# A change to a kernel

A Trainium2 kernel in raw Bass. Each change is traced through the code before it is run; then its result is given, and at the end why.

## The inputs

From the reference program:

~~~python
D_MODEL = 1024
BATCH = 1
SEQ = 256
DEPTH = 2
CTX_LEN = 256
GRID_W = 64
RET_HEADS = 4
RET_DK = 128
RET_DV = 128
RET_W = RET_HEADS * RET_DV
RET_CHUNK = 128
NA_HEADS = 8
NA_DH = 64
NA_W = NA_HEADS * NA_DH
NA_WIN_ROWS = 8
NA_WIN_COLS = 16
NA_ROW_BLOCK = 8
GQA_HEADS = 8
GQA_KV_HEADS = 2
GQA_DH = 64
GQA_W = GQA_HEADS * GQA_DH
GQA_KV_W = GQA_KV_HEADS * GQA_DH
Q_BLOCK = 128
ROPE_THETA = 10000.0
EPS = 1e-6
N_BRANCH = 3
IN_SPLITS = (RET_W, RET_W, RET_W, RET_W, NA_W, NA_W, NA_W, NA_W, GQA_W, GQA_KV_W, GQA_KV_W, GQA_W, N_BRANCH * D_MODEL)
IN_COLS = 4 * RET_W + 4 * NA_W + 2 * GQA_W + 2 * GQA_KV_W + N_BRANCH * D_MODEL
N_MIXERS = 2
N_A = (DEPTH + 1) // 2
N_B = DEPTH // 2
D_FF = 2816
LRU_WIDTH = D_MODEL
LRU_HEADS = 16
LRU_HEAD_DIM = LRU_WIDTH // LRU_HEADS
LRU_C = 8.0
CONV_WIDTH = 4
SG_WIDTH = D_MODEL
SG_HEADS = 8
SG_HEAD_DIM = SG_WIDTH // SG_HEADS
CHUNK = 128
NORM_EPS = 1e-6
_drawn_inputs = setup_inputs
def setup_inputs(seed=0):
    out = dict(first_inputs(seed))
    for name, value in second_inputs(seed + 1).items():
        if name != "x":
            out[name + "_2"] = value
    return out
def setup_inputs(seed=0):
    import zlib
    import numpy as np
    out = dict(_drawn_inputs(seed))
    spreads = {}
    factors = {'norm_w': 2.894,
     'ret_gn_w': 5.487,
     'na_rpb': 8.0,
     'q_norm_w': 8.0,
     'k_norm_w': 8.0,
     'rec_gate_a_b_2': 60.81,
     'rec_gate_x_b_2': 32.919,
     'sg_v_norm_2': 3.601}
    for name, (base, spread) in spreads.items():
        noise = np.random.default_rng([zlib.crc32(name.encode()), seed]).standard_normal(out[name].shape)
        drawn = base * np.exp(spread * noise) if base else spread * noise
        out[name] = jnp.asarray(drawn.astype(out[name].dtype))
    for name, factor in factors.items():
        out[name] = (out[name] * factor).astype(out[name].dtype)
    return out
~~~

## The kernel

This version passes the check below. Parts that the changes do not touch are left out, as marked.

~~~python
from contextlib import ExitStack
import numpy as np
import concourse.bass as bass
from concourse import mybir
F32 = mybir.dt.float32
F32R = mybir.dt.float32r
ALU = mybir.AluOpType
ACT = mybir.ActivationFunctionType
AX_X = mybir.AxisListType.X
P = 128
D = 1024
KC = D // P
SEQ = 256
BOTH = 2 * SEQ
DEPTH = 2
GRID_W = 64
# ... lines 17 to 20 left out
DH = 64
# ... lines 22 to 24 left out
EPS = 1e-6
RAW = 6
SPLIT = 3
AHEAD = 2
IN_AT = dict(zip(
    "rq rk rv rg nq nk nv ng gq gk gv gg mg".split(),
    np.cumsum([0, 512, 512, 512, 512, 512, 512, 512, 512, 512, 128, 128, 512]).tolist(),
))
# ... lines 33 to 56 stand in the diff
                out += [("mg", layer, 2 * q), ("mg", layer, 2 * q + 1), ("w_ret_o", layer, q)]
# ... lines 58 to 60 left out
    for layer in range(DEPTH):
# ... lines 62 to 74 left out
NT = len(TILES)
# ... lines 76 to 84 left out
        cols = slice(P * n, P * n + P)
        if kind == "ada":
            out[t] = a["ada_w"][layer][P * which[1]:P * which[1] + P, D * n:D * n + D]
        elif kind in ("gq", "gg"):
            out[t] = column_tile(a["w_in"][layer], IN_AT[kind] + GQA_COLS[n])
        elif kind in IN_AT:
# ... lines 91 to 93 left out
        elif kind in ("w_na_o", "w_ret_o"):
# ... lines 95 to 97 left out
        elif kind in ("ffn_g", "ffn_u"):
# ... lines 99 to 125 left out
def lay_out_params(a):
    rows = {
# ... lines 128 to 136 left out
        "rec_gate_x_b": by_partition(a["rec_gate_x_b_2"].reshape(1, -1)),
# ... lines 138 to 150 stand in the diff
    pos = np.where(((p % DH) < 32)[:, None], (t // GRID_W)[None], (t % GRID_W)[None]).astype(np.float32)
    ang = (pos * freqs[p % 16][:, None]).astype(np.float32)
    sign = np.where(p % 32 < 16, -1.0, 1.0)[:, None]
# ... lines 154 to 162 stand in the diff
    return np.concatenate([rows[n].astype(np.float32) for n, _ in CONSTS], axis=1)
def lay_out_bias(rpb):
    pad = np.pad(rpb, ((0, 0), (0, 0), (0, 0), (GRID_W - 16, GRID_W - 16)))
    shifted = np.stack([pad[..., GRID_W - 1 - q:2 * GRID_W - 1 - q] for q in range(GRID_W)], axis=3)
    by_row = np.stack([shifted[:, :, 5 - r:11 - r] for r in range(2)], axis=2)
# ... lines 168 to 180 stand in the diff
        self.br, self.branch, self.c, self.cols = br, branch, c, cols
        self.dc, self.evac, self.f, self.first_half = dc, evac, f, first_half
        self.g, self.gate, self.h, self.half_n = g, gate, h, half_n
        self.hp, self.j, self.job, self.k = hp, j, job, k
        self.key_at, self.keys, self.layer, self.live = key_at, keys, layer, live
        self.m, self.m_n, self.mixer, self.norm = m, m_n, mixer, norm
        self.o_use, self.outs, self.part, self.s_use = o_use, outs, part, s_use
        self.slot, self.sq, self.src, self.t = slot, sq, src, t
        self.t_use, self.t_uses, self.tile, self.turn = t_use, t_uses, tile, turn
        self.u, self.up, self.what = u, up, what
class Schedule:
    def __init__(self):
        self.steps = []
        self.counts = {}
        self.uses = {}
        self.tile = 0
        self.half = 0
        self.background = []
        self.due = []
        self.section = None
        self.bn = 0
    def count(self, kind):
        n = self.counts.get(kind, 0)
        self.counts[kind] = n + 1
        return n
    def use(self, bank):
        n = self.uses.get(bank, 0)
        self.uses[bank] = n + 1
        return n
    def add(self, kind, **fields):
        step = Step(kind=kind, n=self.count(kind), **fields)
        self.steps.append(step)
        return step
# ... lines 214 to 216 left out
    def fill(self, slots=1):
# ... lines 218 to 223 left out
    def later(self, parts, add_step):
        self.due.append([parts, add_step])
# ... lines 226 to 233 left out
    def product(self, what, src, n, blocks=KC, parts=(3, 3, 2), **fields):
        kind = TILES[self.tile][0]
        assert kind == what, (kind, what, self.tile)
        first_half = blocks < KC and self.half == 0
        job = Step(kind="job", n=self.use("G"), tile=self.tile, src=src, cols=n, blocks=blocks, what=what,
                   first_half=first_half, half_n=self.count("half") if first_half else None, **fields)
        base = 0 if blocks == KC else 4 * self.half
        if base == 0:
            self.split_ahead(self.tile)
        at = 0
# ... lines 244 to 253 left out
def schedule_layer(s, layer, h_norm):
    live = BOTH if layer == 0 else SEQ
    blocks = live // P
    groups = []
    first = {"h": h_norm}
# ... lines 259 to 261 left out
        return s.product(what, n=n, **src())
# ... lines 263 to 265 left out
        job = proj(name, BOTH)
# ... lines 267 to 275 left out
        job = proj(name, live)
# ... lines 277 to 279 left out
        g.slot = g.n % 2
# ... lines 281 to 283 left out
        units = []
# ... lines 285 to 292 left out
        g.units = units
        g.last_unit = units[-1]
        def slot(i):
            def run():
                if i < len(units):
                    u = units[i]
                    u.s_use = s.use("S")
                    s.add("scores", u=u)
                if 0 <= i - 1 < len(units):
                    u = units[i - 1]
                    u.t_use = s.use("T")
                    s.add("turn_probs", u=u)
                if 0 <= i - 2 < len(units):
                    u = units[i - 2]
                    u.o_use = s.use("O")
                    s.add("values", u=u)
            return run
        slots = [slot(i) for i in range(len(units) + 2)]
# ... lines 311 to 315 left out
    def turn_out(g):
        g.out = s.add("turn_out", g=g, m=s.use("M"))
    def retention_units(g):
        def decay():
            g.decay = s.add("decay", g=g)
        def slot(j):
            def run():
                cols = live if j >= 2 else SEQ
                st = s.add("ret_scores", g=g, j=j, cols=cols, s_use=s.use("S"))
                g.last_scores = st
            return run
# ... lines 327 to 333 stand in the diff
        key("nk", g)
        value("nv", g)
        query("nq", g)
        gate("ng", g)
# ... lines 338 to 344 stand in the diff
            ada_tile(s, section, k)
        del ada[:count]
# ... lines 347 to 359 left out
    def merge(branch, q, last_out):
        br = ("na", "ret", "gqa").index(branch)
        mg = []
# ... lines 363 to 368 stand in the diff
            job = s.product(f"w_{branch}_o", n=live, src=f"o_{branch}", blocks=4, norm=None, parts=None,
                            outs=last_out)
            st = s.add("merge", job=job, dc=dc, br=br, gate=mg[i], cols=live,
                       add_n=s.count("add") if br else None, m_n=s.count("m") if br == 2 else None)
            merged["mg"][dc % 2] = st
    na = [g for g in groups if g.branch == "na"]
# ... lines 375 to 379 left out
    def norm_job(name, g, what, n):
# ... lines 381 to 388 stand in the diff
                g.k_rot = rot
            else:
# ... lines 391 to 397 stand in the diff
        norm_job("gq", g, "query", live)
# ... lines 399 to 409 left out
    norm = new_norm(s, live if layer == 0 else SEQ)
    for dc in range(KC):
        job = s.product("w_out", n=live, src="m", norm=None)
# ... lines 413 to 415 left out
        norm.cols = BOTH
    return norm
def ada_tile(s, section, k):
# ... lines 419 to 424 left out
    if k == KC - 1:
# ... lines 426 to 428 left out
        def turn():
            done.m = s.use("M")
# ... lines 431 to 437 stand in the diff
    norm.units.append(st)
# ... lines 439 to 444 left out
    split = norm.how == "ada"
    st = s.add("normed", norm=norm, k=k, f=s.count("f") if split or norm.how == "out" else None,
               h=s.count("h") if split else None, t_use=s.use("T") if norm.how == "out" else None)
    norm.chunks.append(st)
    return st
def build_schedule():
# ... lines 451 to 457 left out
    norm = new_norm(s, BOTH)
# ... lines 459 to 476 stand in the diff
        follow(s, norm, q, [None] * (2 * q) + ups)
    for layer in range(DEPTH):
        norm = schedule_ffn(s, norm, "h", ("mix_norm", layer))
# ... lines 480 to 492 stand in the diff
    ups = []
# ... lines 494 to 499 left out
def schedule_recurrent(s, norm, weight):
# ... lines 501 to 507 stand in the diff
    s.add("rec_gates", c=KC - 1, s_use=s.use("S"))
    for n in range(KC):
        job = s.product("rec_y", n=SEQ, src="h", norm=None)
# ... lines 511 to 526 left out
def schedule_spatial(s, norm, weight):
# ... lines 528 to 530 left out
    def mix(c):
        s.add("sg_mix", c=c, turn=turns[c], s_use=s.use("S"))
    vnorm = new_norm(s, SEQ, "v", ("sg_v_norm", 0))
# ... lines 534 to 547 stand in the diff
# ... lines 548 to 555 left out
    norm = new_norm(s, SEQ, "h", weight)
    ups = []
    for n in range(KC):
        job = s.product(what, n=SEQ, src="mix", norm=None, mixer=mixer)
# ... lines 560 to 567 left out
def block_kernel(nc, weights, params, consts, tokens, rpb, gate_a, gate_x, spatial, spatial_b, out):
# ... lines 569 to 571 left out
    with ctx:
        def sb(name, shape, dt=F32, stack=None):
            return (stack or ctx).enter_context(nc.sbuf_tensor(name, shape, dt))
        def sem(name):
            return ctx.enter_context(nc.semaphore(name))
# ... lines 577 to 586 left out
        ada = sb("ada", [P, DEPTH, 24, 2])
# ... lines 588 to 593 stand in the diff
        lam = sb("lam", [P, 3, KC])
        square = sb("square", [P, 2, BOTH])
# ... lines 596 to 600 left out
        def C_(name):
            at = CONST_AT[name]
            return con[:, at:at + dict(CONSTS)[name]]
# ... lines 604 to 610 left out
        bias = hb("bias", [P, 2, 2, 6 * GRID_W])
# ... lines 612 to 624 left out
        head_rows = k_s
# ... lines 626 to 629 left out
        hb("reserved", [P, 8 * BOTH + 6 * BOTH + 12 * P + BOTH])
        half_tanh, head_sq = scaled[:, 0, :], scaled[:, 1, :]
        merge_tanh = hb("merge_tanh", [P, 2, BOTH])
        ada_rows = merge_tanh[0:4, :, :].rearrange("p a b -> p (a b)")
        work = hb("work", [P, 4, BOTH])
        probs, probs_t = work[:, 0:2, :], work[:, 2:4, :]
        abs_dif = hb("abs_dif", [P, 3 * P])
# ... lines 637 to 640 left out
# ... lines 641 to 646 stand in the diff
# ... lines 647 to 667 left out
        bank = [ctx.enter_context(nc.psum_tensor(f"bank{i}", [P, 512], F32)) for i in range(8)]
        G, S, T, O, M = bank[0:2], bank[2:4], bank[4:6], bank[6], bank[7]
# ... lines 670 to 678 left out
        m_full, m_free = sem("m_full"), sem("m_free")
# ... lines 680 to 686 stand in the diff
# ... lines 687 to 690 left out
# ... lines 691 to 697 stand in the diff
# ... lines 698 to 732 left out
        def rstd_of(norm):
            return scaled[:, 1, 0:SEQ] if norm.how == "v" else rstd[:, 0:norm.cols]
        def g_buf(g, which):
            if which == "q":
                return q_s[:, g.slot, :]
            if g.branch in ("gqa", "gqa_kv"):
                return k_g[:, :] if which == "k" else v_g[:, :, :]
            return k_s[:, g.slot, :] if which == "k" else v_s[:, g.slot, :, :]
# ... lines 741 to 773 left out
        def _(pool):
# ... lines 775 to 799 left out
            def ret_out_step(st):
                nb = st.g.blocks
                pool.wait_ge(bn_step, st.bn_at + 2 * nb + 1)
# ... lines 803 to 809 stand in the diff
# ... lines 810 to 814 left out
            def spatial_weights_step(st):
# ... lines 816 to 821 stand in the diff
                pool.wait_ge(squared, st.n + 1)
                n = st.blocks * st.norm.cols
                if st.add_n:
                    pool.wait_ge(sq_added, st.add_n)
                pool.tensor_tensor(sum_sq[:, 0:n], sum_sq[:, 0:n], square_of(st), ALU.add).then_inc(sq_added, 1)
# ... lines 827 to 833 stand in the diff
# ... lines 834 to 840 left out
            def mixer_parameters(st):
                if st.n % 2:
                    return
                pool.wait_ge(h_lo_ready, st.norm.chunks[KC - 1].h + 1)
                if st.n == 0:
                    pool.memset(gate_w[:, :, :, :], 0.0).then_inc(mix_zero, 1)
                    pool.wait_ge(mix_zero, 1)
                    for i, w in enumerate((gate_a, gate_x)):
                        halves = w.rearrange("(n two) i j -> two i n j", two=2)
                        for j in range(2):
                            at = slice(DH * j, DH * j + DH)
                            pool.dma_start(gate_w[at, i, :, at], halves[j]).then_inc(mix_landed, 16)
                else:
                    pool.dma_start(ws[:, :, :], spatial.rearrange("h p q -> p h q")).then_inc(mix_landed, 16)
                    rows = spatial_b.rearrange("h p -> (h p)").partition_broadcast(P)
                    pool.dma_start(ws_b[:, :, :].rearrange("p h q -> p (h q)"), rows).then_inc(mix_landed, 16)
# ... lines 857 to 860 left out
            def rec_root_step(st):
                pool.wait_ge(root_out, st.n + 1)
# ... lines 863 to 869 stand in the diff
                if st.kind == "scores" and st.u.bias:
# ... lines 871 to 874 left out
        def _(act):
# ... lines 876 to 898 left out
            def ada_rows_step(st):
                u = st.u
                if u.n:
                    act.wait_ge(m_full, last["section"].m + 1)
                last["section"] = u
                for j, use in enumerate(u.t_uses):
                    if j == 0:
                        act.wait_ge(t_full, use + 1)
                    else:
                        act.wait_ge(tile_used, u.tile + 1)
                    nc.scalar.activation(ada_rows[:, 512 * j:512 * j + 512], T[use % 2][0:4, :], ACT.Copy)\
                        .then_inc(t_free[use % 2], 1)
            def split(t, r, t_static=None):
                base = 0 if r is None else r * RAW
                act.wait_ge(raw_landed[t % RAW], 16 * (t // RAW + 1) if r is None else r * 16 + 16 * (t // RAW + 1))
                if t >= SPLIT:
                    act.wait_ge(tile_used, base + (t - SPLIT + 1))
                nc.scalar.activation(w_hi[:, t % SPLIT, :], raw[:, t % RAW, :], ACT.Copy).then_inc(hi_ready, 1)
            def turn_in_step(st):
# ... lines 918 to 920 left out
                nc.scalar.activation(x[:, st.k, :], T[st.t_use % 2][:, :], ACT.Copy).then_inc(t_free[st.t_use % 2], 1)
            def square_step(st):
                act.wait_ge(*residual_ready(st.up, st.k))
                if st.add_n is not None and st.add_n >= 2:
                    act.wait_ge(sq_added, st.add_n - 1)
                c, n = st.norm.cols, st.blocks
# ... lines 927 to 936 stand in the diff
# ... lines 937 to 1013 left out
            def head_evacuate_step(st):
                n = st.cols
                act.wait_ge(*complete(st.job))
                if st.n >= 1:
                    act.wait_ge(rot_done, st.n)
                nc.scalar.activation(head_rows[:, st.n % 2, 0:n], G[st.job.n % 2][:, 0:n], ACT.Copy)\
# ... lines 1020 to 1029 stand in the diff
                    cnt = 0 if r is None else r * 2
                    act.wait_ge(gate_scaled, cnt + (FC * f + i + 1))
                    nc.scalar.activation(silu_g[:, i % 2, :], silu_g[:, i % 2, :], ACT.Silu).then_inc(silu_ready, 1)
                def hid(i, r=None):
                    cnt = 0 if r is None else r * 2
                    act.wait_ge(hid_ready, cnt + (FC * f + i + 1))
                    nc.scalar.activation(hid_hi[:, i % 2, :], hidden[:, i % 2, :], ACT.Copy).then_inc(hid_hi_ready, 1)
                def round_(i, r=None):
# ... lines 1038 to 1041 left out
                    silu(i + 1, r)
# ... lines 1043 to 1049 stand in the diff
                peeled = 2 if t0 + 3 * FC == NT else 0
# ... lines 1051 to 1095 left out
            def sg_turn_step(st):
                act.wait_ge(t_full, st.t_use + 1)
                nc.scalar.activation(sg_vt[:, st.c % 2, :], T[st.t_use % 2][:, 0:SEQ], ACT.Copy)\
# ... lines 1099 to 1109 stand in the diff
            for st in steps:
# ... lines 1111 to 1113 left out
        def _(dve):
# ... lines 1115 to 1140 left out
            def ada_turn_step(st):
# ... lines 1142 to 1146 left out
                dve.tensor_tensor(ada[:, u.layer, KC * u.c:KC * u.c + KC, :],
                                  M[:, 0:2 * KC].rearrange("p (k j) -> p k j", j=2), b, ALU.add).then_inc(m_free, 1)
# ... lines 1149 to 1151 left out
            def ada_scale_step(st):
                at = PARAM_AT["norm_w"] + KC * st.layer
                dve.wait_ge(m_free, ada_m[st.layer])
                for j in range(2):
                    dve.scalar_tensor_tensor(out=ada_a[:, :, j], in0=ada[:, st.layer, KC:2 * KC, j], scalar=1.0,
# ... lines 1157 to 1164 stand in the diff
                dve.wait_ge(h_hi_ready, st.h + 1)
                dve.scalar_tensor_tensor(out=h_lo[:, k, 0:SEQ], in0=x[:, k, 0:SEQ], scalar=norm_weight(st.norm, k),
                                         in1=h_hi[:, k, 0:SEQ].bitcast(F32), op0=ALU.mult, op1=ALU.subtract)\
# ... lines 1168 to 1174 stand in the diff
# ... lines 1175 to 1180 left out
# ... lines 1181 to 1187 stand in the diff
                    if k == 0:
# ... lines 1189 to 1307 left out
            def ret_out_step(st):
# ... lines 1309 to 1316 left out
                dve.tensor_scalar(ret_rs[:, 0:nb], mean_var[:, 0:nb, 1], EPS, None, ALU.add).then_inc(bn_step, 1)
                dve.wait_ge(ret_pow, st.n + 1)
                for b in range(nb):
                    ins = dve.tensor_scalar(out_rows[:, b, :], O[:, P * b:P * b + P],
# ... lines 1321 to 1338 stand in the diff
                dve.wait_ge(m_free, st.m + 1)
                dve.tensor_tensor(dst[:, 0:SEQ], head_rows[:, st.n % 2, 0:SEQ], head_sq[:, 0:SEQ], ALU.add).then_inc(rot_done, 1)
            def ffn_step(st):
# ... lines 1342 to 1370 left out
                    mult(i + 1, r)
# ... lines 1372 to 1378 stand in the diff
                peeled = 2 if t0 + 3 * FC == NT else 0
# ... lines 1380 to 1459 left out
            run = {"split": lambda st: split(st.t), "turn_in": turn_in_step, "ada_turn": ada_turn_step,
                   "ada_scale": ada_scale_step, "rms": rms_step, "normed": normed_step, "value_turn": value_turn_step,
                   "split_x": split_x_step, "rec_y": rec_y_step, "sg_v": sg_v_step, "sg_u": sg_u_step,
# ... lines 1463 to 1469 stand in the diff
                if st.kind in run:
                    run[st.kind](st)
        @block.tensor
        def _(pe):
# ... lines 1474 to 1525 left out
            def ada_turn_step(st):
                u = st.u
                for use in u.t_uses:
                    pe.wait_ge(*t_out(use))
                pe.wait_ge(m_free, u.m)
                for k in range(KC):
                    ins = nc.tensor.matmul(M[:, 2 * k:2 * k + 2], ada_rows[:, P * k:P * k + P], C_("parts")[0:4, :],
                                           start=True, stop=True)
                ins.then_inc(m_full, 1)
            m_waited, mix_waited = [0], [0]
            def m_base(job):
                return 0 if job.tile < TILES.index(("w_out", 1, 0)) else KC
            def turn_in_step(st):
# ... lines 1539 to 1542 left out
                for b in range(4):
# ... lines 1544 to 1557 stand in the diff
                    return
# ... lines 1559 to 1564 left out
            def value_turn_step(st):
                pe.wait_ge(*evacuated(st.evac.job))
                pe.wait_ge(m_free, st.m)
# ... lines 1568 to 1622 left out
            def ret_out_step(st):
                g = st.g
                pe.wait_ge(*s_out(g.last_scores.s_use))
                pe.wait_ge(m_free, g.v_turn.m + 1)
# ... lines 1627 to 1635 left out
# ... lines 1636 to 1645 stand in the diff
            def ffn_step(st):
                f, t0, norm = st.n, st.t, st.norm
                def up(i, which, r=None, first=False):
                    t = t0 + ffn_tile(which, i)
                    base, cnt = (0, 0) if r is None else (r * 6, r * 2)
                    pe.wait_ge(lo_ready, base + (t + 1))
# ... lines 1652 to 1674 left out
                def round_(i, r=None):
                    up(i + 1, "g", r)
# ... lines 1677 to 1684 stand in the diff
                    round_(2, r)
                down(FC - 1, last=True)
            def rec_gates_step(st):
# ... lines 1688 to 1718 left out
            run = {"product": product_step, "ada_tile": ada_tile_step, "ada_turn": ada_turn_step, "turn_in": turn_in_step, "rms": rms_step,
# ... lines 1720 to 1726 stand in the diff
                    run[st.kind](st)
def kernel(**inputs):
# ... lines 1729 to 1744 left out
    args = [nc.dram_tensor(f"in_{n}", v.shape, F32, kind="ExternalInput").ap() for n, v in arrays.items()]
    args.append(nc.dram_tensor("out", (SEQ, D), F32, kind="ExternalOutput").ap())
# ... lines 1747 to 1749 left out
~~~

## The check

Each version is built for the chip and then run in the instruction-level simulator with its race detector on. The run must end, and the outputs must be finite and agree with the reference within bounds. A version can fail by a data race, a semaphore race, a deadlock, NaN or inf, wrong values, a read of memory that it has not written, or a refusal by the build. The simulator fills memory that was never written with NaN and refuses most reads of bytes that still belong to an earlier tile. The race detector takes semaphore waits and drains, with what follows from them, as order. Queue order serves between TensorE's matmuls and transposes, except in the row-tile case below; on another engine it does not order a compute instruction's write after an earlier compute instruction's read, whatever the distance. It also counts as data races, when nothing orders them, two engines on one PSUM bank and 32-partition quadrant, reads included; two matmuls from different row tiles of one tiling mode into one bank and quadrant; and two Pool instructions in which different Q7 cores both read or both write the same 16 partitions, the cores being counted from each operand's start partition. A wait on an engine's compute instruction covers its earlier compute instructions. Most reads of SBUF or PSUM bytes last written under another tensor's name are refused, padding included.

## Change 1, to the kernel above

~~~diff
--- before.py
+++ after.py
@@ -33,24 +33,27 @@
 GQA_COLS = [np.r_[DH * c:DH * c + DH, DH * (c + 4):DH * (c + 4) + DH] for c in range(4)]
 ADA_FIRST = [(0, 0), (0, 1)]
 ADA_BESIDE = [(0, 2), (1, 0), (1, 1), (1, 2)]
-ADA_SLOTS = [0] * 4 + [3, 3, 2] * 4
+ADA_SLOTS = [0] * 4 + [1] * 12 + [2] * 10
 def tile_order():
     out = [("ada", layer, section, k) for layer, section in ADA_FIRST for k in range(KC)]
     for layer in range(DEPTH):
         ada = [("ada", *section, k) for section in ADA_BESIDE for k in range(KC)] if layer == 0 else []
-        slots = list(ADA_SLOTS)
+        slots = list(ADA_SLOTS) if layer == 0 else [0] * len(ADA_SLOTS)
+        def beside(tile):
+            count = slots.pop(0)
+            found = [tile] + ada[:count]
+            del ada[:count]
+            return found
         for c in range(4):
             for n, name in enumerate(("nk", "nv", "nq", "ng")):
                 out.append((name, layer, c))
         for h in range(4):
             for n, name in enumerate(("rk", "rv", "rq", "rg")):
-                out.append((name, layer, h))
-                count = slots.pop(0)
-                out += ada[:count]
-                del ada[:count]
+                out += beside((name, layer, h))
         for q in range(4):
-            out += [("mg", layer, KC + 2 * q), ("mg", layer, KC + 2 * q + 1), ("w_na_o", layer, q)]
-        out += [("gk", layer, 0), ("gv", layer, 0)]
+            out += beside(("mg", layer, KC + 2 * q)) + beside(("mg", layer, KC + 2 * q + 1))
+            out.append(("w_na_o", layer, q))
+        out += beside(("gk", layer, 0)) + beside(("gv", layer, 0))
         for c in range(4):
             out += [("gq", layer, c), ("gg", layer, c)]
             for q in {0: [], 1: [0], 2: [1], 3: [2, 3]}[c]:
@@ -138,13 +141,13 @@
         "rec_lambda": by_partition(a["rec_lambda_2"]), "sg_v_norm": by_partition(a["sg_v_norm_2"]),
     }
     return np.ascontiguousarray(np.concatenate([rows[n] for n, _ in PARAMS], axis=1))
-CONSTS = [("ident", P), ("mean_all", P), ("mean_head", P), ("swap", P), ("cos", SEQ), ("sin", SEQ),
-          ("dif", 3 * P), ("window", GRID_W), ("parts", 2)]
+CONSTS = [("ident", P), ("swap", P), ("cos", SEQ), ("sin", SEQ),
+          ("dif", 3 * P), ("window", GRID_W), ("parts", 2), ("ones", 1),
+          ("heads", 2)]
 CONST_AT = dict(zip([n for n, _ in CONSTS], np.cumsum([0] + [w for _, w in CONSTS]).tolist()))
 NCONST = sum(w for _, w in CONSTS)
 def shape_tables():
     p = np.arange(P)
-    head = (p[:, None] // DH == p[None, :] // DH)
     partner = np.where(p % 32 < 16, p + 16, p - 16)
     t = np.arange(SEQ)
     freqs = (np.float32(10000.0) ** (-np.arange(16, dtype=np.float32) / 16)).astype(np.float32)
@@ -154,9 +157,9 @@
     qc, kc = (p % GRID_W)[:, None], np.arange(GRID_W)[None]
     start = np.clip(qc - 8, 0, GRID_W - 16)
     rows = {
-        "ident": np.eye(P), "mean_all": np.full((P, P), 1.0 / D), "mean_head": head / DH,
-        "swap": (p[:, None] == partner[None, :]), "cos": np.cos(ang), "sin": np.sin(ang) * sign,
+        "ident": np.eye(P), "swap": (p[:, None] == partner[None, :]), "cos": np.cos(ang), "sin": np.sin(ang) * sign,
         "dif": np.arange(3 * P)[None] - P - p[:, None],
+        "ones": np.full((P, 1), 1.0 / D), "heads": (p[:, None] // DH == np.arange(2)[None]) / DH,
         "parts": (p[:, None] % 2 == np.arange(2)[None]),
         "window": np.where((kc >= start) & (kc < start + 16), 0.0, -1e30),
     }
@@ -168,13 +171,14 @@
     by_row = by_row.reshape(DEPTH, NA_HEADS // 2, 2, 2, 6, GRID_W, GRID_W)
     return by_row.transpose(0, 1, 3, 5, 2, 4, 6).reshape(DEPTH, NA_HEADS // 2, P, 2, 6 * GRID_W)
 class Step:
-    def __init__(self, kind, n, chunks=None, first=None, last=None, units=None, how=None, up_n=None, add_n=None, at=None, b=None, base=None, before=None, bias=None, blocks=None,
+    def __init__(self, kind, n, rows=None, m_spread=None, spread=None, chunks=None, first=None, last=None, units=None, how=None, up_n=None, add_n=None, at=None, b=None, base=None, before=None, bias=None, blocks=None,
                  bn_at=None, br=None, branch=None, c=None, cols=None, dc=None, evac=None, f=None,
                  first_half=None, g=None, gate=None, h=None, half_n=None, hp=None, j=None, job=None, k=None,
                  key_at=None, keys=None, layer=None, live=None, m=None, m_n=None, mixer=None, norm=None,
                  o_use=None, outs=None, part=None, s_use=None, slot=None, sq=None, src=None, t=None,
                  t_use=None, t_uses=None, tile=None, turn=None, u=None, up=None, what=None):
         self.kind, self.n = kind, n
+        self.rows, self.m_spread, self.spread = rows, m_spread, spread
         self.chunks, self.first, self.last, self.units, self.how, self.up_n = chunks, first, last, units, how, up_n
         self.add_n, self.at, self.b, self.base = add_n, at, b, base
         self.before, self.bias, self.blocks, self.bn_at = before, bias, blocks, bn_at
@@ -327,7 +331,7 @@
         def out():
             g.ret_out = s.add("ret_out", g=g, o_use=s.use("O"), bn_at=s.bn)
             s.bn += 2 * blocks + 1
-        return [decay] + [slot(j) for j in range(4)] + [out, rest, rest, lambda: turn_out(g)]
+        return [decay] + [slot(j) for j in range(4)] + [out, rest, lambda: turn_out(g)]
     for c in range(4):
         g = new_group("na", c)
         g.bias = s.add("bias", g=g)
@@ -338,7 +342,7 @@
         s.drain()
         s.background = softmax_units(g)
     ada = [(section, k) for section in ADA_BESIDE for k in range(KC)] if layer == 0 else []
-    slots = list(ADA_SLOTS)
+    slots = list(ADA_SLOTS) if ada else [0] * len(ADA_SLOTS)
     def ada_tiles():
         count = slots.pop(0)
         for section, k in ada[:count]:
@@ -363,6 +367,8 @@
         for dc in (2 * q, 2 * q + 1):
             job = proj("mg", live)
             mg.append(s.add("merge_gate", job=job, slot=dc % 2, before=merged["mg"][dc % 2], cols=live))
+            if branch == "na":
+                ada_tiles()
         if branch == "gqa":
             s.drain()
         for i, dc in enumerate((2 * q, 2 * q + 1)):
@@ -381,8 +387,12 @@
         job = proj(name, n)
         evac = s.add("head_evacuate", job=job, what=what, g=g, cols=n)
         def norm():
-            st = s.add("head_norm", job=job, what=what, g=g, cols=n, m=s.use("M"), evac=evac)
-            s.later(3, lambda: rotate(st))
+            st = s.add("head_norm", job=job, what=what, g=g, cols=n, m=s.use("M"), evac=evac,
+                       rows=s.count("rows"))
+            s.later(1, lambda: spread(st))
+        def spread(st):
+            st.spread = s.add("head_spread", norm=st, g=g, what=what, cols=n, m=s.use("M"))
+            s.later(1, lambda: rotate(st))
         def rotate(st):
             rot = s.add("rotate", norm=st, g=g, what=what, m=s.use("M"))
             if what == "key":
@@ -391,7 +401,9 @@
                 g.q_rot = rot
         s.later(1, norm)
     norm_job("gk", kv, "key", BOTH)
+    ada_tiles()
     value("gv", kv)
+    ada_tiles()
     for c in range(4):
         g = new_group("gqa", c)
         g.kv = kv
@@ -431,7 +443,11 @@
             s.add("ada_turn", u=done)
         s.later(2, turn)
 def new_norm(s, cols, how=None, weight=None):
-    return Step("norm", s.count("norm"), cols=cols, m=s.use("M"), how=how, layer=weight, units=[], chunks=[])
+    return Step("norm", s.count("norm"), cols=cols, how=how, layer=weight, units=[], chunks=[])
+def rms(s, norm):
+    norm.m, norm.rows = s.use("M"), s.count("rows")
+    s.add("rms", norm=norm)
+    norm.m_spread = s.use("M")
 def square(s, norm, k, chunks, up):
     st = s.add("square", norm=norm, k=k, blocks=chunks, up=up, first=not norm.units,
                add_n=s.count("sq_add") if norm.units else None)
@@ -459,18 +475,18 @@
     for k in range(KC):
         square(s, norm, k, 1, ups[k])
         ada_tile(s, ADA_FIRST[1], k)
-    s.add("rms", norm=norm)
+    rms(s, norm)
     s.turn_due()
     for layer in range(DEPTH):
         if layer:
-            s.add("rms", norm=norm)
+            rms(s, norm)
         norm.how, norm.layer = "ada", layer
         s.add("ada_scale", layer=layer)
         for k in range(KC):
             normed(s, norm, k)
         norm = schedule_layer(s, layer, norm)
     norm.how, norm.layer = "residual", ("final_norm_w", 0)
-    s.add("rms", norm=norm)
+    rms(s, norm)
     before, norm = norm, new_norm(s, SEQ, "h", ("ffn1_norm", 0))
     for q in range(KC // 2):
         ups = [normed(s, before, k) for k in (2 * q, 2 * q + 1)]
@@ -480,13 +496,15 @@
         mixer = schedule_recurrent if layer == 0 else schedule_spatial
         norm = mixer(s, norm, ("ffn2_norm", layer))
         norm = schedule_ffn(s, norm, *((("h", ("ffn1_norm", 1))) if layer == 0 else ("out", ("final_norm", 0))))
-    s.add("rms", norm=norm)
+    rms(s, norm)
     for k in range(KC):
         normed(s, norm, k)
     s.add("store")
     assert s.tile == NT
     return s
 def schedule_ffn(s, norm, how, weight):
+    norm.m, norm.rows = s.use("M"), s.count("rows")
+    norm.m_spread = s.use("M")
     ffn = s.add("ffn", t=s.tile, norm=norm, job=s.uses["G"], s_use=s.uses["S"])
     s.tile += 3 * FC
     after = new_norm(s, SEQ, how, weight)
@@ -501,7 +519,7 @@
     for n in range(KC):
         job = s.product("rec_r", n=SEQ, src="h", norm=norm if n == 0 else None)
         if n == 0:
-            s.add("rms", norm=norm)
+            rms(s, norm)
         s.add("conv", job=job, c=n, norm=norm)
         if n >= 1:
             s.add("rec_gates", c=n - 1, s_use=s.use("S"))
@@ -534,14 +552,14 @@
     for n in range(KC):
         job = s.product("sg_v", n=SEQ, src="h", norm=norm if n == 0 else None)
         if n == 0:
-            s.add("rms", norm=norm)
+            rms(s, norm)
         square(s, vnorm, n, 1, s.add("sg_v", job=job, c=n, norm=norm))
         if n == 4:
             s.add("spatial_weights", t_uses=[s.use("T"), s.use("T")])
     for n in range(KC):
         job = s.product("sg_u", n=SEQ, src="h", norm=None)
         if n == 0:
-            s.add("rms", norm=vnorm)
+            rms(s, vnorm)
         s.add("sg_u", job=job, c=n)
         normed(s, vnorm, n)
         if n >= 1:
@@ -588,6 +606,7 @@
         ada_a = sb("ada_a", [P, KC, 2])
         eps = sb("eps", [P, 1])
         neg_half = sb("neg_half", [P, 1])
+        stats = sb("stats", [P, 2, 8])
         log_g = sb("log_g", [P, 3, 16])
         gn_half = sb("gn_half", [P, 8])
         q_norm = sb("q_norm", [P, 2])
@@ -641,6 +660,7 @@
         hybrid.close()
         branch_sum = square
         sum_sq = scaled[:, 0, :]
+        row_mean, row_rstd = stats[:, 0, :], stats[:, 1, :]
         silu_g = sb("silu_g", [P, 2, SEQ])
         hidden = sb("hidden", [P, 2, SEQ])
         hid_hi = sb("hid_hi", [P, 2, SEQ], F32R)
@@ -680,7 +700,7 @@
         par_landed, con_landed, tok_landed = sem("par_landed"), sem("con_landed"), sem("tok_landed")
         set_up_dve, set_up_act, set_up_pool = sem("set_up_dve"), sem("set_up_act"), sem("set_up_pool")
         squared, sq_added = sem("squared"), sem("sq_added")
-        rstd_ready = sem("rstd_ready")
+        mean_rows, rstd_rows = sem("mean_rows"), sem("rstd_rows")
         f_ready, shifted, h_hi_ready, h_lo_ready = sem("f_ready"), sem("shifted"), sem("h_hi_ready"), sem("h_lo_ready")
         renormed, a_ready = sem("renormed"), sem("a_ready")
         bias_landed, bias_ready = [sem("bias_landed0"), sem("bias_landed1")], sem("bias_ready")
@@ -691,7 +711,7 @@
         decay_cut = sem("decay_cut")
         bn_step, ret_pow = sem("bn_step"), sem("ret_pow")
         o_hi_ready, o_lo_ready = sem("o_hi_ready"), sem("o_lo_ready")
-        head_rstd, qk_normed, cos_ready, rot_done = sem("head_rstd"), sem("qk_normed"), sem("cos_ready"), sem("rot_done")
+        cos_ready, rot_done = sem("cos_ready"), sem("rot_done")
         added = sem("added")
         m_hi_ready, m_lo_ready = sem("m_hi_ready"), sem("m_lo_ready")
         residual_half = sem("residual_half")
@@ -803,7 +823,7 @@
                 half = neg_half[:, 0:1].to_broadcast([P, nb])
                 pool.tensor_tensor(ret_rs[:, 0:nb], ret_rs[:, 0:nb], half, ALU.pow).then_inc(ret_pow, 1)
             def rotate_step(st):
-                pool.wait_ge(qk_normed, st.n + 1)
+                pool.wait_ge(m_free, st.norm.spread.m + 1)
                 dst = g_buf(st.g, "k" if st.what == "key" else "q")
                 pool.tensor_tensor(head_rows[:, st.n % 2, 0:SEQ], dst[:, 0:SEQ], C_("cos"), ALU.mult).then_inc(cos_ready, 1)
             def merge_step(st):
@@ -816,6 +836,14 @@
                 pool.wait_ge(mix_landed, 6 * 16)
                 pool.affine_select(out=ws[:, :, :], in_=ws[:, :, :], compare_op=ALU.is_ge, fill=0.0, base=0,
                                    pattern=[[0, KC], [-1, P]], channel_multiplier=1).then_inc(ws_cut, 1)
+            def row_rstd_of(rows, n):
+                pool.wait_ge(mean_rows, rows + 1)
+                pool.tensor_tensor(row_rstd[:, 0:n], row_mean[:, 0:n], neg_half[:, 0:1].to_broadcast([P, n]), ALU.pow)\
+                    .then_inc(rstd_rows, 1)
+            def rms_step(st):
+                row_rstd_of(st.norm.rows, st.norm.cols // P)
+            def head_norm_step(st):
+                row_rstd_of(st.rows, 2 * st.cols // P)
             def square_step(st):
                 if st.first:
                     return
@@ -827,7 +855,8 @@
             def ffn_step(st):
                 mixer_parameters(st)
                 f = st.n
-                pool.wait_ge(rstd_ready, st.norm.n + 1)
+                row_rstd_of(st.norm.rows, SEQ // P)
+                pool.wait_ge(m_free, st.norm.m_spread + 1)
                 def scale_silu(i, r=None):
                     cnt = 0 if r is None else r * 2
                     pool.wait_ge(silu_ready, cnt + (FC * f + i + 1))
@@ -863,7 +892,7 @@
                 pool.wait_ge(gated_ready, st.n + 1)
                 v = g_x[:, st.c, :]
                 pool.tensor_tensor(v, v, th[:, st.c, :], ALU.mult).then_inc(bx_ready, 1)
-            run = {"square": square_step, "bias": bias_step, "decay": decay_step, "ret_out": ret_out_step,
+            run = {"square": square_step, "rms": rms_step, "head_norm": head_norm_step, "bias": bias_step, "decay": decay_step, "ret_out": ret_out_step,
                    "rotate": rotate_step, "merge": merge_step, "spatial_weights": spatial_weights_step,
                    "ffn": ffn_step, "rec_gates": rec_gates_step, "rec_root": rec_root_step}
             for st in steps:
@@ -927,10 +956,6 @@
                 src = sg_v[:, st.k:st.k + n, :] if st.norm.how == "v" else x[:, st.k:st.k + n, 0:c]
                 nc.scalar.activation(square_of(st).rearrange("p (a b) -> p a b", a=n), src, ACT.Square)\
                     .then_inc(squared, 1)
-            def rms_step(st):
-                norm = st.norm
-                act.wait_ge(m_full, norm.m + 1)
-                nc.scalar.activation(rstd_of(norm), M[:, 0:norm.cols], ACT.Sqrt, bias=eps[:, 0:1]).then_inc(m_free, 1)
             def split_x_step(st):
                 act.wait_ge(*residual_ready(st.up, st.k))
                 nc.scalar.activation(h_hi[:, st.k, 0:SEQ], x[:, st.k, 0:SEQ], ACT.Copy, scale=norm_weight(st.norm, st.k))\
@@ -1020,10 +1045,6 @@
                     .then_inc(head_copied, 1)
                 nc.scalar.activation(head_sq[:, 0:n], G[st.job.n % 2][:, 0:n], ACT.Square)\
                     .then_inc(g_free[st.job.n % 2], 1)
-            def head_norm_step(st):
-                n = st.cols
-                act.wait_ge(m_full, st.m + 1)
-                nc.scalar.activation(head_sq[:, 0:n], M[:, 0:n], ACT.Sqrt, bias=eps[:, 0:1]).then_inc(m_free, 1)
             def ffn_step(st):
                 f, t0 = st.n, st.t
                 def silu(i, r=None):
@@ -1043,7 +1064,6 @@
                     if r is not None or a + 4 < NT:
                         split(a + 4, r)
                 split(t0 + 2, None)
-                rms_step(st)
                 split(t0 + 3, None)
                 silu(0)
                 round_(0)
@@ -1099,11 +1119,11 @@
                     .then_inc(t_free[st.t_use % 2], 1)
             def sg_mix_step(st):
                 mix_split(st.c, KC + st.n)
-            run = {"split": split_step, "ada_rows": ada_rows_step, "turn_in": turn_in_step, "square": square_step, "rms": rms_step,
+            run = {"split": split_step, "ada_rows": ada_rows_step, "turn_in": turn_in_step, "square": square_step,
                    "normed": normed_step, "evacuate": evacuate_step, "value_rows": value_rows_step,
                    "gate": gate_step, "merge_gate": merge_gate_step, "merge": merge_step, "scores": scores_step,
                    "turn_probs": turn_probs_step, "turn_out": turn_out_step, "decay": decay_step,
-                   "head_evacuate": head_evacuate_step, "head_norm": head_norm_step, "ffn": ffn_step,
+                   "head_evacuate": head_evacuate_step, "ffn": ffn_step,
                    "rec_gates": rec_gates_step, "split_x": split_x_step, "rec_decay": rec_decay_step, "rec_root": rec_root_step,
                    "rec_out": rec_out_step, "sg_v": sg_v_step, "sg_u": sg_u_step, "sg_turn": sg_turn_step,
                    "sg_mix": sg_mix_step}
@@ -1157,8 +1177,14 @@
                                              in1=par[:, at:at + KC], op0=ALU.add, op1=ALU.mult).then_inc(a_ready, 1)
             def rms_step(st):
                 norm = st.norm
-                dve.wait_ge(m_free, norm.m + 1)
-                dve.reciprocal(rstd_of(norm), rstd_of(norm)).then_inc(rstd_ready, 1)
+                mean_rows_of(norm.m, norm.rows, norm.cols // P)
+                dve.wait_ge(m_full, norm.m_spread + 1)
+                dve.tensor_copy(rstd_of(norm), M[:, 0:norm.cols]).then_inc(m_free, 1)
+            def mean_rows_of(m, rows, n):
+                dve.wait_ge(m_full, m + 1)
+                if rows:
+                    dve.wait_ge(rstd_rows, rows)
+                dve.tensor_scalar(row_mean[:, 0:n], M[:, 0:n], EPS, None, ALU.add).then_inc(mean_rows, 1)
             def split_x_step(st):
                 k = st.k
                 dve.wait_ge(*residual_ready(st.up, k))
@@ -1168,7 +1194,7 @@
                     .then_inc(h_lo_ready, 1)
             def scaled_product(st, dst, norm=None):
                 if norm is not None:
-                    dve.wait_ge(rstd_ready, norm.n + 1)
+                    dve.wait_ge(m_free, norm.m_spread + 1)
                 dve.wait_ge(*complete(st.job))
                 dve.tensor_tensor(dst, G[st.job.n % 2][:, 0:SEQ], rstd[:, 0:SEQ], ALU.mult)\
                     .then_inc(g_free[st.job.n % 2], 1)
@@ -1181,7 +1207,7 @@
             def normed_step(st):
                 norm, k, c = st.norm, st.k, st.norm.cols
                 if k == 0:
-                    dve.wait_ge(rstd_ready, norm.n + 1)
+                    dve.wait_ge(m_free, norm.m_spread + 1)
                 if st.h is not None and k >= 2:
                     dve.wait_ge(h_lo_ready, st.h - 1)
                 if norm.how == "ada":
@@ -1321,18 +1347,18 @@
                                             mean_var[:, b, 0:1], ret_rs[:, b:b + 1], ALU.subtract, ALU.mult)
                 ins.then_inc(o_free, 1)
             def head_norm_step(st):
-                n = st.cols
-                dve.wait_ge(m_free, st.m + 1)
-                dve.reciprocal(head_sq[:, 0:n], head_sq[:, 0:n]).then_inc(head_rstd, 1)
-            def rotate_step(st):
-                n, norm = st.norm.cols, st.norm
+                mean_rows_of(st.m, st.rows, 2 * st.cols // P)
+            def head_spread_step(st):
+                n, norm = st.cols, st.norm
                 dst = g_buf(st.g, "k" if st.what == "key" else "q")
                 at = PARAM_AT["k_norm_w"] + st.g.layer
                 w = par[:, at:at + 1] if st.what == "key" else q_norm[:, st.g.layer:st.g.layer + 1]
-                dve.wait_ge(head_rstd, norm.n + 1)
+                dve.wait_ge(m_full, st.m + 1)
                 dve.wait_ge(head_copied, norm.n + 1)
-                dve.scalar_tensor_tensor(out=dst[:, 0:n], in0=head_rows[:, norm.n % 2, 0:n], scalar=w, in1=head_sq[:, 0:n],
-                                         op0=ALU.mult, op1=ALU.mult).then_inc(qk_normed, 1)
+                dve.scalar_tensor_tensor(out=dst[:, 0:n], in0=head_rows[:, norm.n % 2, 0:n], scalar=w, in1=M[:, 0:n],
+                                         op0=ALU.mult, op1=ALU.mult).then_inc(m_free, 1)
+            def rotate_step(st):
+                dst = g_buf(st.g, "k" if st.what == "key" else "q")
                 dve.wait_ge(m_full, st.m + 1)
                 dve.tensor_tensor(head_sq[:, 0:SEQ], M[:, 0:SEQ], C_("sin"), ALU.mult).then_inc(m_free, 1)
                 dve.wait_ge(cos_ready, st.n + 1)
@@ -1372,7 +1398,7 @@
                 split(t0 + 2)
                 rms_step(st)
                 split(t0 + 3)
-                dve.wait_ge(rstd_ready, st.norm.n + 1)
+                dve.wait_ge(m_free, st.norm.m_spread + 1)
                 gate(0)
                 mult(0)
                 round_(0)
@@ -1463,7 +1489,7 @@
                    "ffn_residual": ffn_residual_step, "gate": gate_step, "merge": merge_step, "gated_residual": gated_residual_step,
                    "plain_residual": plain_residual_step, "scores": scores_step, "turn_probs": turn_probs_step,
                    "values": values_step, "turn_out": turn_out_step, "ret_scores": ret_scores_step,
-                   "ret_out": ret_out_step, "head_norm": head_norm_step, "rotate": rotate_step, "ffn": ffn_step,
+                   "ret_out": ret_out_step, "head_norm": head_norm_step, "head_spread": head_spread_step, "rotate": rotate_step, "ffn": ffn_step,
                    "conv": conv_step_dve, "rec_decay": rec_decay_step, "rec_scan": rec_scan_step,
                    "rec_out": rec_out_step, "spatial_weights": spatial_weights_step, "sg_mix": sg_mix_step}
             for st in steps:
@@ -1544,14 +1570,24 @@
                     ins = nc.tensor.transpose(T[st.t_use % 2][:, P * b:P * b + P], tok[:, b, P * st.k:P * st.k + P], ident)
                 ins.then_inc(t_full, 1)
             def rms_step(st):
-                norm = st.norm
-                c, units = norm.cols, norm.units
-                pe.wait_ge(sq_added, units[-1].add_n + 1)
+                norm_mean(st.norm)
+                norm_spread(st.norm)
+            def norm_mean(norm):
+                c, halves = norm.cols, norm.units[0].blocks
+                pe.wait_ge(sq_added, norm.units[-1].add_n + 1)
                 if norm.m:
                     pe.wait_ge(m_free, norm.m)
-                for j in range(units[0].blocks):
-                    ins = nc.tensor.matmul(M[:, 0:c], C_("mean_all"), sum_sq[:, c * j:c * j + c], start=(j == 0),
-                                           stop=(j == units[0].blocks - 1))
+                for b in range(c // P):
+                    for j in range(halves):
+                        ins = nc.tensor.matmul(M[:, b:b + 1], sum_sq[:, c * j + P * b:c * j + P * b + P], C_("ones"),
+                                               start=(j == 0), stop=(j == halves - 1))
+                ins.then_inc(m_full, 1)
+            def norm_spread(norm):
+                pe.wait_ge(rstd_rows, norm.rows + 1)
+                pe.wait_ge(m_free, norm.m_spread)
+                for b in range(norm.cols // P):
+                    ins = nc.tensor.matmul(M[:, P * b:P * b + P], row_rstd[:, b:b + 1].to_broadcast([P, P]), ident,
+                                           start=True, stop=True)
                 ins.then_inc(m_full, 1)
             def normed_step(st):
                 if st.norm.how != "out":
@@ -1636,10 +1672,20 @@
             def head_norm_step(st):
                 pe.wait_ge(*evacuated(st.job))
                 pe.wait_ge(m_free, st.m)
-                nc.tensor.matmul(M[:, 0:st.cols], C_("mean_head"), head_sq[:, 0:st.cols], start=True, stop=True)\
-                    .then_inc(m_full, 1)
+                for b in range(st.cols // P):
+                    ins = nc.tensor.matmul(M[:, 2 * b:2 * b + 2], head_sq[:, P * b:P * b + P], C_("heads"), start=True,
+                                           stop=True)
+                ins.then_inc(m_full, 1)
+            def head_spread_step(st):
+                pe.wait_ge(rstd_rows, st.norm.rows + 1)
+                pe.wait_ge(m_free, st.m)
+                for b in range(st.cols // P):
+                    for j in range(2):
+                        w = row_rstd[:, 2 * b + j:2 * b + j + 1].to_broadcast([P, DH])
+                        ins = nc.tensor.matmul(M[DH * j:DH * j + DH, P * b:P * b + P], w, ident, start=True, stop=True)
+                ins.then_inc(m_full, 1)
             def rotate_step(st):
-                pe.wait_ge(qk_normed, st.n + 1)
+                pe.wait_ge(m_free, st.norm.spread.m + 1)
                 pe.wait_ge(m_free, st.m)
                 dst = g_buf(st.g, "k" if st.what == "key" else "q")
                 nc.tensor.matmul(M[:, 0:SEQ], C_("swap"), dst[:, 0:SEQ], start=True, stop=True).then_inc(m_full, 1)
@@ -1677,8 +1723,9 @@
                     up(i + 1, "u", r)
                     down(i, r)
                 up(0, "g", first=True)
-                rms_step(st)
+                norm_mean(norm)
                 up(0, "u")
+                norm_spread(norm)
                 round_(0)
                 with pe.Fori(0, (FC - 2) // 2) as r:
                     round_(1, r)
@@ -1720,7 +1767,7 @@
                    "normed": normed_step, "value_turn": value_turn_step, "scores": scores_step,
                    "turn_probs": turn_probs_step, "values": values_step, "turn_out": turn_out_step,
                    "ret_scores": ret_scores_step, "ret_out": ret_out_step, "head_norm": head_norm_step,
-                   "rotate": rotate_step, "ffn": ffn_step, "rec_gates": rec_gates_step,
+                   "head_spread": head_spread_step, "rotate": rotate_step, "ffn": ffn_step, "rec_gates": rec_gates_step,
                    "spatial_weights": spatial_weights_step, "sg_turn": sg_turn_step, "sg_mix": sg_mix_step}
             for st in steps:
                 if st.kind in run:
~~~

### Trace

1. The hunks in order, without judgement.
 - `ADA_SLOTS`, `tile_order` and `beside`: placement of the 32 side ada tiles.
 - `CONSTS` and `shape_tables`: `mean_all` and `mean_head` go; `ones` [P,1] and `heads` [P,2] come.
 - `Step`: fields `rows`, `m_spread`, `spread`.
 - `retention_units`: one `rest` slot fewer. `slots`/`ada_tiles`: calls after `mg` (na), `gk` and `gv`.
 - `norm_job`: a `head_spread` step with its own M use between `head_norm` and `rotate`.
 - `new_norm`, `rms`, `schedule_ffn`: M use moved from norm creation to rms, plus a second use `m_spread`, and a `rows` count.
 - SBUF: `stats` [P,2,8], views `row_mean` and `row_rstd`. Semaphores: `mean_rows` and `rstd_rows` replace `rstd_ready`; `head_rstd` and `qk_normed` go.
 - Pool: `row_rstd_of`, in rms, head_norm and ffn. ACT: the Sqrt steps of rms and head_norm are removed. DVE: `mean_rows_of`, a copy of M into rstd, `head_spread_step`. PE: `norm_mean`, `norm_spread`, head mean and head spread.

2. Do tile order and schedule agree? The slot list has 4+12+10 = 26 entries, and it is popped 16 times for retention, 8 times for `mg` of na, and twice for gk and gv: 26. The sum is 0+12+20 = 32, equal to 4 sections times KC = 8. For layer 1 both sides use 26 zeros. The schedule pops after each `mg` projection, where `beside` puts the tiles, and after `norm_job("gk", ...)` and `value("gv", kv)`. The retention calls stand in left-out lines whose count, by the previous tile order, was 16. No mismatch is shown.

3. Are the new constants written before use? `CONSTS` and `rows` both hold `ones` and `heads`, and the concatenation goes by the names in `CONSTS`. They arrive in the same `con` load. Const width falls by 256 and rises by 3 columns; `stats` adds 16 columns. SBUF usage shrinks there, so no sum is needed.

4. Are shapes and values sound? For a norm of 512 columns, `c // P` = 4, so `M[:, 0:4]` receives token means: stationary `sum_sq[:, 128 columns]` contracted with 1/1024 gives tokens on partitions. With two halves, j=0 starts and j=1 accumulates into the same column before the next b starts, so a later start cannot cut an open group. The spread uses a broadcast column as stationary and `ident` as moving: out[i, t] = rstd[t], which is right. For heads of 512 columns, 8 values fill `stats` exactly. The head spread writes partitions 0:64 and 64:128, legal column starts, with full K on each.

5. Are operands legal for their engines? Pool's pow reads and writes `stats` and `neg_half`, all in SBUF. DVE's `scalar_tensor_tensor` takes one PSUM tensor, `M[:, 0:n]`, and one SBUF tensor, `head_rows`; the Trainium skill's PSUM page allows at most one tensor input from PSUM. PE writes only M.

6. Can `row_mean` be overwritten while Pool reads it? DVE waits `rstd_rows >= rows`, that is, all earlier Pool pows have completed. Closed. Can `row_rstd` be overwritten while PE reads it for an earlier spread? Pool waits `mean_rows >= rows+1`; DVE's increment follows `m_full >= m+1`, and that increment sits on a later matmul than the earlier spread. The TensorE page says matmuls start and complete in program order, so the read is over. Closed, provided each M use is reached.

7. Now the M bank handshake. The convention is visible in the unchanged lines: use number u waits `m_free >= u`, publishes `m_full` once, and its consumer increments `m_free` once. `ada_turn_step` shows this: PE `pe.wait_ge(m_free, u.m)`, `ins.then_inc(m_full, 1)`, DVE `...ALU.add).then_inc(m_free, 1)`. The deleted ACT rms line also ended in `.then_inc(m_free, 1)`, so the old mean use was freed there.

8. Who frees the mean use now? `rms` takes `norm.m` and then `norm.m_spread = s.use("M")` with nothing between, so `m_spread = m + 1`. The readers of the mean columns reduce to one line in `mean_rows_of`: `dve.tensor_scalar(row_mean[:, 0:n], M[:, 0:n], EPS, None, ALU.add).then_inc(mean_rows, 1)`. It increments `mean_rows`, not `m_free`. Pool's `row_rstd_of` increments `rstd_rows` alone. ACT no longer has an rms step.

9. Does PE need that increment? `norm_spread` has `pe.wait_ge(rstd_rows, norm.rows + 1)` and then `pe.wait_ge(m_free, norm.m_spread)`. With numbers, taking m = 1 at the first rms (one ada turn before it): PE waits `m_free >= 1`, met by the ada turn. It issues the means, and `m_full` becomes 2. DVE waits `m_full >= 2`, writes the row means, and `mean_rows` becomes 1. Pool sets `rstd_rows` to 1. PE passes the first wait and then needs `m_free >= 2`, while it stands at 1. DVE's next instruction is `dve.wait_ge(m_full, norm.m_spread + 1)`, i.e. 3, which only PE's spread supplies; its `.then_inc(m_free, 1)` comes after that wait.

10. Could another step raise `m_free` meanwhile? Any other increment belongs to a use of M numbered below m, already counted, or above m+1, whose PE producer stands behind the blocked spread in queue order. The pending second ada turn is issued by `s.turn_due()` after `rms(s, norm)`, so it is above. If the number of earlier turns is 0 or 2 instead of 1, the same gap of one remains, since m and the freed total shift together.

11. The middle and last trips show the same gap. For heads, `head_norm_step` on DVE is again only `mean_rows_of`, and `head_spread` waits `m_free >= st.m`, where st.m exceeds the head mean's use. For ffn, PE runs `norm_mean`, `up(0, "u")`, `norm_spread`, and DVE runs `rms_step`; no `m_free` increment lies between. These places are never reached, since the first rms blocks.

12. Does anything earlier fail differently? Before the first rms the changed code touches only tile order and constants; `ada`, `turn_in` and `square` steps are unchanged. The mean matmuls wait `sq_added`, and DVE's read follows `m_full`, so no unordered access is met on the way.

13. Weighing: the missing free of the mean's M use is certain on every schedule and occurs at the first rms. PE waits for `m_free` and DVE waits for `m_full`, each held by the other. The forecast is a hang.

Verdict before the run: it deadlocks (chance of passing: 3 in 100).

### Result

The version deadlocked.

~~~text
DeadlockException: Deadlock detected!
simulate(): machine quiescent with 34 timeline(s) still parked — deadlock:
  core 0 I-16586: parked on SemWait { wait: SyncWait { sync_type: semaphore, id: 107, ant_name: Some("lo_ready"), wait_mode: sem_ge_reg, wait_value: None, wait_reg: Some("SP_tmp_65") }, receive_overhead_ns: 0 }
  core 0 I-172: parked on SemWait { wait: SyncWait { sync_type: semaphore, id: 141, ant_name: Some("biased"), wait_mode: sem_ge_imm, wait_value: Some(4), wait_reg: None }, receive_overhead_ns: 8 }
  core 0 I-3381: parked on SemWait { wait: SyncWait { sync_type: semaphore, id: 120, ant_name: Some("m_full"), wait_mode: sem_ge_imm, wait_value: Some(3), wait_reg: None }, receive_overhead_ns: 7 }
  core 0 I-6746: parked on SemWait { wait: SyncWait { sync_type: semaphore, id: 121, ant_name: Some("m_free"), wait_mode: sem_ge_imm, wait_value: Some(2), wait_reg: None }, receive_overhead_ns: 29 }
  core 0 I-766: parked on SemWait { wait: SyncWait { sync_type: semaphore, id: 132, ant_name: Some("f_ready"), wait_mode: sem_ge_imm, wait_value: Some(1), wait_reg: None }, receive_overhead_ns: 8 }
[cut]
~~~

## Trying a fix

Steps 8 to 10 found it: m_full parks at 3, m_free at 2. The row-mean read must free M, for rms, ffn and heads alike, and Pool can wait on that. Separately, ada_rows aliases merge_tanh, so ADA_SLOTS must complete no section between merge gates and merges.

~~~diff
--- before.py
+++ after.py
@@ -34,5 +34,5 @@
 ADA_FIRST = [(0, 0), (0, 1)]
 ADA_BESIDE = [(0, 2), (1, 0), (1, 1), (1, 2)]
-ADA_SLOTS = [0] * 4 + [1] * 12 + [2] * 10
+ADA_SLOTS = [0] * 4 + [2] * 12 + [1] * 6 + [0] * 2 + [1] * 2
 def tile_order():
     out = [("ada", layer, section, k) for layer, section in ADA_FIRST for k in range(KC)]
@@ -701,5 +701,5 @@
         set_up_dve, set_up_act, set_up_pool = sem("set_up_dve"), sem("set_up_act"), sem("set_up_pool")
         squared, sq_added = sem("squared"), sem("sq_added")
-        mean_rows, rstd_rows = sem("mean_rows"), sem("rstd_rows")
+        rstd_rows = sem("rstd_rows")
         f_ready, shifted, h_hi_ready, h_lo_ready = sem("f_ready"), sem("shifted"), sem("h_hi_ready"), sem("h_lo_ready")
         renormed, a_ready = sem("renormed"), sem("a_ready")
@@ -837,12 +837,12 @@
                 pool.affine_select(out=ws[:, :, :], in_=ws[:, :, :], compare_op=ALU.is_ge, fill=0.0, base=0,
                                    pattern=[[0, KC], [-1, P]], channel_multiplier=1).then_inc(ws_cut, 1)
-            def row_rstd_of(rows, n):
-                pool.wait_ge(mean_rows, rows + 1)
+            def row_rstd_of(m, n):
+                pool.wait_ge(m_free, m + 1)
                 pool.tensor_tensor(row_rstd[:, 0:n], row_mean[:, 0:n], neg_half[:, 0:1].to_broadcast([P, n]), ALU.pow)\
                     .then_inc(rstd_rows, 1)
             def rms_step(st):
-                row_rstd_of(st.norm.rows, st.norm.cols // P)
+                row_rstd_of(st.norm.m, st.norm.cols // P)
             def head_norm_step(st):
-                row_rstd_of(st.rows, 2 * st.cols // P)
+                row_rstd_of(st.m, 2 * st.cols // P)
             def square_step(st):
                 if st.first:
@@ -856,5 +856,5 @@
                 mixer_parameters(st)
                 f = st.n
-                row_rstd_of(st.norm.rows, SEQ // P)
+                row_rstd_of(st.norm.m, SEQ // P)
                 pool.wait_ge(m_free, st.norm.m_spread + 1)
                 def scale_silu(i, r=None):
@@ -1185,5 +1185,5 @@
                 if rows:
                     dve.wait_ge(rstd_rows, rows)
-                dve.tensor_scalar(row_mean[:, 0:n], M[:, 0:n], EPS, None, ALU.add).then_inc(mean_rows, 1)
+                dve.tensor_scalar(row_mean[:, 0:n], M[:, 0:n], EPS, None, ALU.add).then_inc(m_free, 1)
             def split_x_step(st):
                 k = st.k
~~~

Each mean use now frees M once, and PE's wait for m_free orders later frees after it. The slots still number 26 and place 32 tiles; sections end at retention slots 8, 12 and 16 and beside gv, never between merge_gate and merge. The remaining risk is order in left-out lines: setup of neg_half, the last na merge's read before the gv rows, and the T banks held across mg. Passing is more likely than not. Chance of passing: 72 in 100.

The patched version passed the check.

The run confirms that freeing the mean use of M ends the hang; the patched version was not run on a chip. No order beyond need is added. The cause's "must complete no section between merge gates and merges" is unproven: `merge_tanh` is shared in print, but when `ada_rows_step` is added rests on left-out lines, and no run tested that hunk alone. It gives up part of the spreading: 8 ada tiles, not 20, stand beside `mg`, `gk` and `gv`.

## Why change 1 failed

The deciding rule is the code's own: use u of M may start only after u earlier frees, so every use needs one increment of `m_free`, even when the next use follows at once and another semaphore already orders the data. Before the change the deleted ACT Sqrt steps supplied it for each mean use. The Trainium skill's page on debugging hangs lists unsatisfiable semaphore waits as a cause of hangs, so a chip would stop as well.

The trace in hindsight. The forecast was right, and by the real cause; steps 8 and 9 decided it and hold. The patched version bears this out. Step 12 is too narrow in saying that only tile order and constants change before the first rms: `new_norm` no longer takes an M use there, which does not alter the verdict. Step 2 rests partly on left-out retention lines, step 9 on an assumed single earlier turn, which the message fits. One gap: step 2 checked only counts for the ada tiles moved beside `mg`, not that `ada_rows` views `merge_tanh`. By the printed slots, two sections end at the second `mg` of q = 0 and of q = 2. Whether their rows are written before the merges there the printed code does not settle, and no run shows it, since the patched version moved those ends together with the other mend.

To carry over. When a change adds a numbered use of a buffer, or moves or deletes the reader of one, count for each use one increment of the semaphore that frees the buffer, and check that this increment does not itself wait on anything that the next use supplies.
